# A change to a kernel

A Trainium2 kernel in Tile for eight cores. Each change is traced through the code before it is run; then its result is given, and at the end why.

## The inputs

From the reference program:

~~~python
D_MODEL = 2048
BATCH = 1
SEQ = 256
DEPTH = 2
POOL_WIDTH = D_MODEL // 2
POOL_WINDOWS = (2, 4, 8, 16)
POOL_GROUP = POOL_WIDTH // len(POOL_WINDOWS)
HEAD_DIM = 128
N_HEADS = (D_MODEL - POOL_WIDTH) // HEAD_DIM
N_KV = 2
GROUP_SIZE = N_HEADS // N_KV
ATT_WIDTH = N_HEADS * HEAD_DIM
KV_WIDTH = N_KV * HEAD_DIM
CMP_LEN = 32
CMP_STRIDE = 16
SLC_LEN = 64
SLC_TOPK = 16
WIN = 512
Q_BLOCK = 128
SLC_Q_CHUNK = 32
D_FF = -(-8 * D_MODEL // (3 * 256)) * 256
IN_COLS = POOL_WIDTH + ATT_WIDTH + 6 * KV_WIDTH + 3 * N_HEADS
NORM_EPS = 1e-6
NEG_INF = -1e30
FORCE_BONUS = 1e3
kernel_name = "hymba_pool_nsa_alibi_adaln_block"
_drawn_inputs = setup_float32
def setup_float32(seed: int = 0) -> dict:
    key = jax.random.key(0)
    ks = jax.random.split(key, 17)
    f32 = jnp.float32
    nrm = lambda k, shape, s: jax.random.normal(k, shape, f32) * s
    L = DEPTH
    return {
        "x": nrm(ks[0], (BATCH, SEQ, D_MODEL), 1.0),
        "c": nrm(ks[1], (BATCH, D_MODEL), 1.0),
        "w_ada": nrm(ks[2], (L, D_MODEL, 6 * D_MODEL), 0.5 * D_MODEL ** -0.5),
        "b_ada": nrm(ks[3], (L, 6 * D_MODEL), 0.02),
        "norm_g": 1.0 + nrm(ks[4], (L, 2, D_MODEL), 0.05),
        "w_in": nrm(ks[5], (L, D_MODEL, IN_COLS), D_MODEL ** -0.5),
        "q_gain": 1.0 + nrm(ks[6], (L, HEAD_DIM), 0.05),
        "k_gain": 1.0 + nrm(ks[7], (L, 3, HEAD_DIM), 0.05),
        "pe_cmp": nrm(ks[8], (L, 2, CMP_LEN, HEAD_DIM), 0.5),
        "w_cmp1": nrm(ks[9], (L, 2, CMP_LEN * HEAD_DIM, HEAD_DIM), (CMP_LEN * HEAD_DIM) ** -0.5),
        "w_cmp2": nrm(ks[10], (L, 2, HEAD_DIM, HEAD_DIM), HEAD_DIM ** -0.5),
        "w_pool": nrm(ks[11], (L, len(POOL_WINDOWS), POOL_GROUP, POOL_GROUP), POOL_GROUP ** -0.5),
        "pool_scale": 1.0 + nrm(ks[12], (L, POOL_WIDTH), 0.05),
        "w_out": nrm(ks[13], (L, D_MODEL, D_MODEL), D_MODEL ** -0.5),
        "w_gate_up": nrm(ks[14], (L, D_MODEL, 2 * D_FF), D_MODEL ** -0.5),
        "w_down": nrm(ks[15], (L, D_FF, D_MODEL), D_FF ** -0.5),
    }
def setup_float32(seed=0):
    import zlib
    import numpy as np
    out = dict(_drawn_inputs(seed))
    spreads = {}
    factors = {'q_gain': 8.0, 'k_gain': 8.0, 'pool_scale': 4.175}
    for name, (base, spread) in spreads.items():
        noise = np.random.default_rng([zlib.crc32(name.encode()), seed]).standard_normal(out[name].shape)
        drawn = base * np.exp(spread * noise) if base else spread * noise
        out[name] = __import__('jax').numpy.asarray(drawn.astype(out[name].dtype))
    for name, factor in factors.items():
        out[name] = (out[name] * factor).astype(out[name].dtype)
    return out
def setup_inputs():
    return {k: jnp.asarray(v).astype(jnp.bfloat16) for k, v in setup_float32(0).items()}
~~~

## The kernel

This version passes the check below. Parts that the changes do not touch are left out, as marked.

~~~python
import numpy as np
import ml_dtypes
import concourse.bass as bass
from concourse import mybir
ALL = ("core_a", "core_b", "hbm")
AF = mybir.ActivationFunctionType
OP = mybir.AluOpType
AX = mybir.AxisListType
BF = mybir.dt.bfloat16
F32 = mybir.dt.float32
GROUPS = [list(range(8))]
T, D, L = 256, 2048, 2
FF = 704
EPS = 1e-6
NEG = -1e30
BLOCKS = [[0], [1]]
WINDOW_BYTES = 850_000
def input_shard_spec():
    return {
        "x": (None, None, ALL),
        "norm_g": (None, None, ALL),
        "w_out": (None, None, ALL),
        "w_down": (None, ALL, None),
        "w_pool": (None, ("core_a", "core_b"), None, "hbm"),
        "pool_scale": (None, ALL),
        "w_cmp1": (None, "core_b", None, None),
        "pe_cmp": (None, "core_b", None, None),
    }
# ... lines 29 to 62 left out
def kernel(tc, ins, outs):
# ... lines 64 to 71 left out
    SYNC = mybir.DependencyInfo(mybir.DependencyClass.Sync, mybir.DependencyReason.DATA)
    stream = []
    def wdma(out_ap, in_ap, cost=1.0):
        d = nc.sync.dma_start(out=out_ap, in_=in_ap)
        n = 2 * cost
        for e in out_ap.shape:
            n *= e
        after = 0
        for prev, pn in reversed(stream):
            if after + n > WINDOW_BYTES:
                tc.add_manual_dep(d.ins, prev.ins.name, SYNC, reason="weight stream window")
                break
            after += pn
        stream.append((d, n))
        return d
# ... lines 87 to 90 left out
    cst = tc.sbuf_pool(name="cst", bufs=1)
    wp = tc.sbuf_pool(name="wp", bufs=1)
# ... lines 93 to 95 left out
    with cst as cst, wp as wp, ap_ as act, ps_acc as ps_acc, ps_sm as ps_sm:
        def acc(shape, dt=F32):
            return ps_acc.tile(shape, dt, name="acc", tag="acc")
        def small(shape, dt=F32):
            return ps_sm.tile(shape, dt, name="smps", tag="smps")
        vr = cst.tile([58, 128], BF, name="vr")
        cols = cst.tile([128, 16], F32, name="cols")
        xa = cst.tile([128, 2, 256], BF, name="xa")
        identb = cst.tile([128, 128], BF, name="identb")
        ident = cst.tile([128, 128], F32, name="ident")
# ... lines 106 to 113 left out
        def pid_loads():
            for l in range(L):
                nc.sync.dma_start(
                    out=vr[16 + 12 * l : 28 + 12 * l, :],
                    in_=ins["b_ada"][l : l + 1, :].rearrange("o (j c e) -> (o j) c e", j=6, c=8)[:, bass.ds(pid, 1), :].rearrange(
                        "j c (f p) -> j (c f) p", p=128
                    ),
                )
            nc.sync.dma_start(out=cols[:], in_=cols_d[bass.ds(pid, 1)].rearrange("o p n -> p (o n)"))
        ones = cst.tile([128, 1], BF, name="ones")
        nc.vector.memset(ones[:], 1.0)
        W = [dict() for _ in range(L)]
        def load_ada(l, j):
            t = wp.tile([128, 16, 256], BF, name=f"ada{j}", tag=f"ada{j % 3}")
            src = ins["w_ada"][l, :, bass.ds(pid * 256 + j * 2048, 256)].rearrange("(k p) n -> p k n", p=128)
            for k0, k1 in ((0, 6), (6, 11), (11, 16)):
                wdma(t[:, k0:k1], src[:, k0:k1])
            W[l]["ada", j] = t
        def col(l, o, n):
            return ins["w_in"][l][:, bass.ds(o, n)].rearrange("(k p) n -> p k n", p=128)
        def load_kv(l):
            hg = wp.tile([128, 16, 88], BF, name="w_hg")
            wdma(hg[:, :, 0:64], col(l, (rr // 2) * 256 + gg * 128 + (rr % 2) * 64 + 2048, 64), 2.0)
            wdma(hg[:, :, 64:88], ins["w_in"][l][:, 3584:3608].rearrange("(k p) n -> p k n", p=128), 2.0)
            mn = wp.tile([128, 16, 128], BF, name="w_mn")
            for h in (0, 8):
                wdma(mn[:, h : h + 8], col(l, rr * 256 + gg * 128 + 2560, 128)[:, h : h + 8], 2.0)
            c1 = wp.tile([64, 32, 128], BF, name="w_c1")
            c1s = ins["w_cmp1"][l, 0].rearrange("(l h d) n -> h d l n", l=32, h=2)[bass.ds(rr % 2, 1)].rearrange("h d l n -> d (h l) n")
            for h in (0, 16):
                wdma(c1[:, h : h + 16], c1s[:, h : h + 16], 2.0)
            W[l].update(hg=hg, mn=mn, c1=c1)
        def load_qu(l):
            wq = wp.tile([128, 16, 128], BF, name="w_q")
            for h in (0, 8):
                wdma(wq[:, h : h + 8], col(l, pid * 128 + 1024, 128)[:, h : h + 8], 2.0)
            wu = wp.tile([128, 16, 256], BF, name="w_u")
            wdma(wu[:, 0:8], col(l, (pid // 2) * 256, 256)[:, 0:8])
            wdma(wu[:, 8:16], col(l, (pid // 2) * 256, 256)[:, 8:16])
            c2 = wp.tile([128, 2, 128], BF, name="w_c2")
            wdma(c2[:], ins["w_cmp2"][l].rearrange("i p n -> p i n"))
            wpl = wp.tile([128, 2, 128], BF, name="w_pl")
            wdma(wpl[:], ins["w_pool"][l, 0].rearrange("(k p) n -> p k n", p=128))
            W[l].update(q=wq, u=wu, c2=c2, pl=wpl)
        def load_out(l):
            wo = wp.tile([128, 16, 256], BF, name="w_o")
            src = ins["w_out"][l].rearrange("(k p) n -> p k n", p=128)
            wdma(wo[:, 0:8], src[:, 0:8])
            wdma(wo[:, 8:16], src[:, 8:16])
            W[l]["o"] = wo
        def load_gu(l):
            ts = {}
            for c0, cn, cw in ((0, 256, 256), (256, 448, 512)):
                for h in range(2):
                    t = wp.tile([128, 8, 2, cw], BF, name=f"w_gu{c0}_{h}")
                    for k in range(0, 8, 2):
                        kk = h * 8 + k
                        s = ins["w_gate_up"][l, kk * 128 : (kk + 2) * 128, :].rearrange("(k p) (s c n) -> p k s c n", p=128, s=2, c=8)
                        for q in range(2):
                            wdma(t[:, k : k + 2, q, 0:cn], s[:, :, q, bass.ds(pid, 1), c0 : c0 + cn].rearrange("p k c n -> p k (c n)"))
                    ts[c0, h] = t
            W[l]["gu"] = ts
        def load_down(l):
            ts = []
            last = LAST[l]
            wdma(last[0:64, :], ins["w_down"][l, 640:704, :])
            for q in range(4):
                t = wp.tile([128, 5, 512], BF, name=f"w_d{q}")
                src = ins["w_down"][l, 0:640, q * 512 : q * 512 + 512].rearrange("(k p) n -> p k n", p=128)
                wdma(t[:, 0:3], src[:, 0:3])
                wdma(t[:, 3:5], src[:, 3:5])
                ts.append(t)
            W[l]["d"] = (ts, last)
        LAST = [cst.tile([128, 2048], BF, name=f"w_dl{l}") for l in range(L)]
        AT = []
        for b, blk in enumerate(BLOCKS):
            AT.append(cst.tile([128, 6, 128 * len(blk)], BF, name=f"A{b}"))
            nc.gpsimd.memset(AT[b][64:128, 5, :], 0.0)
        for l in range(L):
            nc.gpsimd.memset(LAST[l][64:128, :], 0.0)
        for l in range(L):
            load_ada(l, 0)
            if l == 0:
                pid_loads()
            load_ada(l, 1)
            if l == 0:
                pe_raw = cst.tile([64, 64], BF, name="pe_raw")
# ... lines 201 to 205 left out
                alibi = cst.tile([128, 2, 272], BF, name="alibi")
                ptab = cst.tile([128, 3, 128], BF, name="ptab")
# ... lines 208 to 211 left out
                wdma(ptab[:], pool_d[bass.ds(pid // 2, 1)].rearrange("o p t n -> p (o t) n"))
            load_ada(l, 2)
            load_out(l)
            load_ada(l, 3)
            load_ada(l, 4)
            load_gu(l)
            load_down(l)
            load_ada(l, 5)
        vps = small([128, 58], BF)
        nc.tensor.transpose(vps[:], vr[:], identb[0:58, 0:58])
        vc = cst.tile([128, 58], F32, name="vc")
        nc.vector.tensor_copy(vc[:], vps[:])
        th = cst.tile([128, 16], F32, name="cth")
        nc.scalar.activation(th[:], vc[:, 0:16], AF.Tanh, scale=0.5)
        cs = cst.tile([128, 16], F32, name="cs")
        nc.vector.scalar_tensor_tensor(out=cs[:], in0=th[:], scalar=1.0, in1=vc[:, 0:16], op0=OP.add, op1=OP.mult)
        cond = cst.tile([128, 16], BF, name="cond")
        nc.vector.tensor_scalar(out=cond[:], in0=cs[:], scalar1=0.5, scalar2=None, op0=OP.mult)
        qg = cst.tile([128, 2], F32, name="qg")
        nc.vector.tensor_scalar(out=qg[:], in0=vc[:, 48:50], scalar1=128.0**-0.5, scalar2=None, op0=OP.mult)
        mg = cst.tile([128, 2], F32, name="mg")
        for l in range(L):
# ... lines 234 to 238 left out
        peT = cst.tile([64, 64], BF, name="peT")
# ... lines 240 to 243 left out
        X = []
        for b, blk in enumerate(BLOCKS):
            n = 128 * len(blk)
            xt = act.tile([128, 2, n], F32, name=f"x{b}_0")
            nc.vector.tensor_copy(xt[:], xps[:, :, blk[0] * 128 : blk[0] * 128 + n])
            X.append(xt)
        MOD = [dict() for _ in range(L)]
        def ada(l, j):
            w = W[l]["ada", j]
            p = small([128, 2])
            for ft in range(2):
                for k in range(16):
                    nc.tensor.matmul(p[:, ft : ft + 1], lhsT=w[:, k, ft * 128 : ft * 128 + 128], rhs=cond[:, k : k + 1], start=k == 0, stop=k == 15)
            m = cst.tile([128, 2], F32, name=f"mod{l}_{j}")
            c0 = 16 + 12 * l + 2 * j
            nc.vector.tensor_tensor(out=m[:], in0=p[:], in1=vc[:, c0 : c0 + 2], op=OP.add)
            if j in (1, 4):
                g0 = 40 + 4 * l + (0 if j == 1 else 2)
                nc.vector.scalar_tensor_tensor(out=m[:], in0=m[:], scalar=1.0, in1=vc[:, g0 : g0 + 2], op0=OP.add, op1=OP.mult)
            if j == 5:
                nc.vector.tensor_scalar(out=m[:], in0=m[:], scalar1=0.5, scalar2=None, op0=OP.mult)
            MOD[l][j] = m
        def gather(dst, src):
            with tc.collective(replica_groups=GROUPS, shared_outs=[dst], sems=1) as cc:
                (recv,) = cc.sems
                inc = cc.remote_dma_broadcast_einops(
                    dst.bitcast(mybir.dt.uint16), src.bitcast(mybir.dt.uint16), remote_sem=recv, repeat="R p f -> S p R f")
                cc.wait_inc(recv, inc, acquire=[dst])
        def alltoall(dst, src):
            with tc.collective(replica_groups=GROUPS, shared_outs=[dst], sems=1) as cc:
                (recv,) = cc.sems
                inc = cc.remote_dma_broadcast_einops(dst, src, remote_sem=recv, rearrange="R p S f -> S p R f")
                cc.wait_inc(recv, inc, acquire=[dst])
        def rsq(p, m, scale, expo, nm):
            n = p.shape[0]
            t = act.tile([n, m], F32, name=f"{nm}_ms")
            nc.vector.tensor_scalar(out=t[:], in0=p, scalar1=scale, scalar2=EPS, op0=OP.mult, op1=OP.add)
            o = act.tile([n, m], F32, name=f"{nm}_rs")
            nc.gpsimd.tensor_tensor(out=o[:], in0=t[:], in1=expo, op=OP.pow)
            return o
        def bcast(r, blk_n, nm, psum=None):
            p = small([128, 128 * blk_n])
            for i in range(blk_n):
                nc.tensor.matmul(p[:, i * 128 : i * 128 + 128], lhsT=r[:, i : i + 1].to_broadcast([128, 128]), rhs=ident[:], start=True, stop=True)
            return p
        def norm_send(l, b, which):
            nb = len(BLOCKS[b])
            n = 128 * nb
            xt = X[b]
            w = 2 * (n + 1)
            wt = w + 2 * nb
            snd = act.tile([128, wt], BF, name=f"snd{b}")
            sv = snd[:, 0:w].rearrange("p (f n) -> p f n", f=2)
            gp, sh = MOD[l][1 if which == 0 else 4], MOD[l][0 if which == 0 else 3]
            sq = act.tile([128, 2, n], BF, name=f"xsq{b}")
            nc.scalar.activation(sq[:], xt[:], AF.Square)
            p = small([128, nb])
            for i in range(nb):
                for ft in range(2):
                    nc.tensor.matmul(p[:, i : i + 1], lhsT=sq[:, ft, i * 128 : i * 128 + 128], rhs=ones[:], start=ft == 0, stop=ft == 1)
            for ft in range(2):
                nc.vector.tensor_scalar(out=sv[:, ft, 0:n], in0=xt[:, ft, :], scalar1=gp[:, ft : ft + 1], scalar2=None, op0=OP.mult)
            nc.vector.tensor_copy(sv[:, :, n : n + 1], sh[:].rearrange("p (f o) -> p f o", o=1))
            nc.vector.tensor_copy(snd[:, w:wt].bitcast(F32), p[:])
            rcv = act.tile([128, 8, wt], BF, name=f"rcv{which}_{b}", tag=f"rcv_{b}")
            gather(rcv[:], snd[:])
            R[b] = rcv
        def rstd(b, which):
            nb = len(BLOCKS[b])
            n = 128 * nb
            rcv = R[b]
            w = 2 * (n + 1)
            ss = act.tile([128, nb], F32, name=f"ss{b}")
            nc.vector.tensor_reduce(out=ss[:], in_=rcv[:, :, w : w + 2 * nb].bitcast(F32).rearrange("p r t -> p t r"), axis=AX.X, op=OP.add)
            r = rsq(ss[:], nb, 1.0 / D, cols[:, 6 : 6 + nb], f"x{b}")
            yield
            bp = bcast(r, nb, "x")
            bc = act.tile([128, n], F32, name=f"rbc{which}_{b}", tag=f"rbc_{b}")
            nc.scalar.copy(bc[:], bp[:])
            BC[b] = bc
        def ktile(rcv, k, n):
            r, ft = k // 2, k % 2
            return rcv[:, r, ft * (n + 1) : ft * (n + 1) + n + 1]
        def proj_mm(b, lhs, m):
            n = 128 * len(BLOCKS[b])
            p = acc([128, n + 1])
            for k in range(16):
                nc.tensor.matmul(p[0:m, :], lhsT=lhs(k), rhs=ktile(R[b], k, n), start=k == 0, stop=k == 15)
            return p
        def proj_ev(b, p, m, nm):
            n = 128 * len(BLOCKS[b])
            bias = act.tile([128, 1], F32, name=f"{nm}_b{b}")
            nc.vector.tensor_copy(bias[0:m], p[0:m, n : n + 1])
            t = act.tile([128, n], F32, name=f"{nm}_t{b}", tag=f"{dict(u0='hg', u1='mn').get(nm, nm)}_t{b}")
            nc.vector.tensor_tensor(out=t[0:m], in0=p[0:m, 0:n], in1=BC[b][0:m, :], op=OP.mult)
            return t, bias
        def headnorm(t, bias, b, gain, expo, dst, nm):
            nb = len(BLOCKS[b])
            n = 128 * nb
            sq = act.tile([128, n], BF, name=f"{nm}_sq{b}")
            nc.scalar.activation(sq[:], t[:], AF.Square, bias=bias[:])
            yield
            p = small([128, nb])
            for i in range(nb):
                nc.tensor.matmul(p[:, i : i + 1], lhsT=sq[:, i * 128 : i * 128 + 128], rhs=ones[:], start=True, stop=True)
            r = rsq(p[:], nb, 1.0 / 128, expo, f"{nm}{b}")
            m = t
            nc.vector.tensor_scalar(out=m[:], in0=t[:], scalar1=bias[:], scalar2=None, op0=OP.add)
            yield
            bp = bcast(r, nb, nm)
            nc.vector.scalar_tensor_tensor(out=dst, in0=m[:], scalar=gain, in1=bp[:], op0=OP.mult, op1=OP.mult)
        def pe_bias(l):
            if l == 0:
                peps = small([64, 64], BF)
                nc.tensor.transpose(peps[:], pe_raw[:], identb[0:64, 0:64])
                nc.vector.tensor_copy(peT[:], peps[:])
            p = small([128, 1])
            for i in range(32):
                nc.tensor.matmul(p[:], lhsT=W[l]["c1"][:, i, :], rhs=peT[:, 32 * l + i : 32 * l + i + 1], start=i == 0, stop=i == 31)
            t = act.tile([128, 1], F32, name="hidpe")
            nc.vector.tensor_copy(t[:], p[:])
            KV[l]["hidpe"] = t
        KV = [dict() for _ in range(L)]
        R, BC = {}, {}
        def dims(b):
            n = 128 * len(BLOCKS[b])
            if len(BLOCKS) == 1:
                return n, 0, 15
            return (n, 0, 7) if b == 0 else (n, 7, 15)
        def kv_stage(l, b):
            n, jl, jh = dims(b)
            nb = n // 128
            t0 = BLOCKS[b][0] * 128
            nj = jh - jl
            kvw = n + 32
            kch = KV[l]["kch"]
            snd = act.tile([128, kvw], BF, name=f"kvs{b}")
            if 2 * nj < 32:
                nc.gpsimd.memset(snd[:, n + 2 * nj : kvw], 0.0)
            rs = rstd(b, 0)
            next(rs)
            ph = proj_mm(b, lambda k: W[l]["hg"][:, k, :], 88)
            pm = proj_mm(b, lambda k: W[l]["mn"][:, k, :], 128)
            for _ in rs:
                pass
            tm, bm = proj_ev(b, pm, 128, "mn")
            hn = headnorm(tm, bm, b, mg[:, l : l + 1], expo2[:, 0:nb], snd[:, 0:n], "mn")
            next(hn)
            t, bias = proj_ev(b, ph, 88, "hg")
            nc.scalar.activation(kch[:, t0 : t0 + n], t[0:64, :], AF.Identity, bias=bias[0:64])
            yield
            next(hn)
            if KV[l].get("hidpe") is None:
                pe_bias(l)
            hp = small([128, nj])
# ... lines 399 to 402 left out
            nc.vector.tensor_scalar(
                out=snd[:, n : n + 2 * nj].bitcast(F32), in0=hp[:], scalar1=KV[l]["hidpe"][:], scalar2=0.5, op0=OP.add, op1=OP.mult
            )
            gr = act.tile([128, n], F32, name=f"gr{b}")
            nc.vector.tensor_scalar(out=gr[64:88, :], in0=t[64:88, :], scalar1=bias[64:88], scalar2=None, op0=OP.add)
            yield
            for _ in hn:
                pass
            rk = act.tile([128, 8, kvw], BF, name=f"rkv{b}")
            gather(rk[:], snd[:])
            KV[l]["rk", b] = rk
            gp = small([128, nb, 3])
            for i in range(nb):
                nc.tensor.matmul(gp[:, i, :], lhsT=gr[64:88, i * 128 : i * 128 + 128], rhs=cols[64:88, 8:11], start=True, stop=True)
            gt = act.tile([128, nb, 3], F32, name=f"gt{b}")
            nc.scalar.activation(gt[:], gp[:], AF.Tanh, scale=0.5)
            gates = act.tile([128, nb, 3], F32, name=f"gates{b}")
            nc.vector.tensor_scalar(out=gates[:], in0=gt[:], scalar1=1.0, scalar2=0.5, op0=OP.add, op1=OP.mult)
            if BLOCKS[b][0] == 0:
                nc.vector.tensor_scalar(out=gates[:, 0, 0:1], in0=gates[:, 0, 0:1], scalar1=cols[:, 4:5], scalar2=None, op0=OP.mult)
            KV[l]["gates", b] = gates
        def qu_stage(l, b):
            nb = len(BLOCKS[b])
            n = 128 * nb
            s2 = act.tile([128, 2 * n], BF, name=f"s2_{b}")
            KV[l]["s2", b] = s2
            pq = proj_mm(b, lambda k: W[l]["q"][:, k, :], 128)
            tq, bq = proj_ev(b, pq, 128, "q")
            qT = act.tile([128, n], BF, name=f"qT{b}")
            KV[l]["qT", b] = qT
            hn = headnorm(tq, bq, b, qg[:, l : l + 1], cols[:, 6 : 6 + nb], qT[:], "q")
            next(hn)
            yield
            pu0 = proj_mm(b, lambda k: W[l]["u"][:, k, 0:128], 128)
            next(hn)
            uT = act.tile([128, 2, n], BF, name=f"uT{b}")
            tu, bu = proj_ev(b, pu0, 128, "u0")
            nc.scalar.activation(uT[:, 0, :], tu[:], AF.Identity, bias=bu[:])
            yield
            pu1 = proj_mm(b, lambda k: W[l]["u"][:, k, 128:256], 128)
            for _ in hn:
                pass
            tu, bu = proj_ev(b, pu1, 128, "u1")
            nc.scalar.activation(uT[:, 1, :], tu[:], AF.Identity, bias=bu[:])
            yield
# ... lines 448 to 451 left out
            z = act.tile([128, nb, 128], BF, name=f"z{b}")
            nc.scalar.copy(z[:], zp[:])
            KV[l]["z", b] = z
            yield
            pp = small([128, n])
            for i, tt in enumerate(BLOCKS[b]):
                o = pp[:, i * 128 : i * 128 + 128]
                zt = zfind(l, tt)
                if tt == 0:
                    nc.tensor.matmul(o, lhsT=zt, rhs=ptab[:, 0, :], start=True, stop=True)
                else:
                    nc.tensor.matmul(o, lhsT=zfind(l, 0), rhs=ptab[:, 1, :], start=True, stop=False)
                    nc.tensor.matmul(o, lhsT=zt, rhs=ptab[:, 2, :], start=False, stop=True)
            nc.vector.tensor_scalar(out=s2[:, 0:n], in0=pp[:], scalar1=vc[:, 56 + l : 57 + l], scalar2=None, op0=OP.mult)
        def zfind(l, tt):
            for b, blk in enumerate(BLOCKS):
                if tt in blk:
                    return KV[l]["z", b][:, blk.index(tt), :]
        def kfind(l, kt):
            for b, blk in enumerate(BLOCKS):
                if kt in blk:
                    return KV[l]["kv", b], KV[l]["v", b], blk.index(kt)
        def attend(l, b):
            n, jl, jh = dims(b)
            nj = jh - jl
            nb = n // 128
            s2, gates, qT, kcT = KV[l]["s2", b], KV[l]["gates", b], KV[l]["qT", b], KV[l]["kcT"]
            rk = KV[l]["rk", b]
            kv = act.tile([128, 4, n + 32], BF, name=f"kvg{b}")
# ... lines 481 to 484 left out
            v = act.tile([128, nb, 2, 128], BF, name=f"v{b}")
            KV[l]["v", b] = v
            hv = kv[:, :, n : n + 2 * nj].bitcast(F32)
            hs = act.tile([128, 2, nj], F32, name=f"hs{b}")
            nc.vector.tensor_tensor(out=hs[:], in0=hv[:, 0:4:2, :], in1=hv[:, 1:4:2, :], op=OP.add)
            th = act.tile([128, 2, nj], F32, name=f"hth{b}")
            nc.scalar.activation(th[:], hs[:], AF.Tanh)
            hb = act.tile([128, 2, nj], BF, name=f"hb{b}")
            nc.vector.scalar_tensor_tensor(out=hb[:], in0=th[:], scalar=1.0, in1=hs[:], op0=OP.add, op1=OP.mult)
            SP = {}
# ... lines 495 to 509 left out
            NM, SM, PP = {}, {}, {}
            for i, tt in enumerate(BLOCKS[b]):
                NM[i] = act.tile([128, 3], F32, name=f"nm{tt}")
# ... lines 513 to 520 left out
            ksq = act.tile([128, nj], BF, name=f"ksq{b}")
            nc.scalar.activation(ksq[:], kp[:], AF.Square)
            kf = act.tile([128, nj], F32, name=f"kf{b}")
# ... lines 524 to 526 left out
            for i, tt in enumerate(BLOCKS[b]):
                nk = tt + 1
                SM[i] = act.tile([128, 3], F32, name=f"sm{tt}")
                PP[i] = act.tile([128, 2, nk * 128], BF, name=f"P{tt}")
# ... lines 531 to 533 left out
            vcm = act.tile([nj, 128], BF, name=f"vcm{b}")
            nc.vector.tensor_copy(vcm[:], vp[:])
            KV[l]["cmp"].append((vcm, jl, jh))
            yield
            ss_ = small([nj, 1])
# ... lines 539 to 544 left out
            for i, tt in enumerate(BLOCKS[b]):
                nk = tt + 1
                njt = 7 if (len(BLOCKS) == 2 and b == 0) else 15
                cmps = KV[l]["cmp"][: (1 if njt == 7 else None)]
                P, sm, nm = PP[i], SM[i], NM[i]
                cp = small([128, 16])
                nc.tensor.matmul(cp[:, 0:njt], lhsT=identb[:], rhs=alibi[:, tt, 256 : 256 + njt], start=True, stop=False)
                nc.tensor.matmul(cp[:, 0:njt], lhsT=qT[:, i * 128 : i * 128 + 128], rhs=kcT[:, 0:njt], start=False, stop=True)
                nc.vector.tensor_reduce(out=nm[:, 0:1], in_=cp[:, 0:njt], axis=AX.X, op=OP.max, negate=True)
                Pc = act.tile([128, 16], BF, name=f"Pc{tt}")
                nc.scalar.activation(Pc[:, 0:njt], cp[:, 0:njt], AF.Exp, bias=nm[:, 0:1], accum_out=sm[:, 0:1])
                w = act.tile([128, 3], F32, name=f"w{tt}")
                nc.vector.reciprocal(w[:, 1:3], sm[:, 1:3])
                nc.vector.tensor_tensor(out=w[:, 1:3], in0=w[:, 1:3], in1=gates[:, i, 1:3], op=OP.mult)
                for s in range(2):
                    nc.vector.tensor_scalar(out=P[:, s, :], in0=P[:, s, :], scalar1=w[:, 1 + s : 2 + s], scalar2=None, op0=OP.mult)
                nc.vector.reciprocal(w[:, 0:1], sm[:, 0:1])
                nc.vector.tensor_tensor(out=w[:, 0:1], in0=w[:, 0:1], in1=gates[:, i, 0:1], op=OP.mult)
                nc.vector.tensor_scalar(out=Pc[:, 0:njt], in0=Pc[:, 0:njt], scalar1=w[:, 0:1], scalar2=None, op0=OP.mult)
                yield
                tp = small([128, 2 * nk + len(cmps), 128], BF)
                for s in range(2):
                    for kt in range(nk):
# ... lines 568 to 570 left out
                PT = act.tile([128, 2 * nk, 128], BF, name=f"PT{tt}")
                nc.vector.tensor_copy(PT[:], tp[:, 0 : 2 * nk, :])
                PTc = act.tile([16, len(cmps), 128], BF, name=f"PTc{tt}")
# ... lines 574 to 580 left out
                        _, vv, vi = kfind(l, kt)
                        nc.tensor.matmul(op_[:], lhsT=vv[:, vi, s, :], rhs=PT[:, s * nk + kt, :], start=first, stop=False)
                        first = False
                for ci, (vcm_, a0, a1) in enumerate(cmps):
                    nc.tensor.matmul(op_[:], lhsT=vcm_[:], rhs=PTc[0 : a1 - a0, ci, :], start=False, stop=ci == len(cmps) - 1)
                nc.scalar.copy(s2[:, n + i * 128 : n + i * 128 + 128], op_[:])
            rc = act.tile([128, 8, 2 * n], BF, name=f"rc2_{b}", tag=f"b8_{b}")
            gather(rc[:], s2[:])
            KV[l]["rc", b] = rc
        def out_stage(l, b):
            n = 128 * len(BLOCKS[b])
            rc = KV[l]["rc", b]
            p = acc([128, 2, n])
            for ft in range(2):
                for s in range(2):
                    for r in range(8):
                        nc.tensor.matmul(
                            p[:, ft, :],
                            lhsT=W[l]["o"][:, s * 8 + r, ft * 128 : ft * 128 + 128],
                            rhs=rc[:, r, s * n : s * n + n],
                            start=s == 0 and r == 0,
                            stop=s == 1 and r == 7,
                        )
            xn = act.tile([128, 2, n], F32, name=f"x{b}_1")
            g1 = MOD[l][2]
            for ft in range(2):
                nc.vector.scalar_tensor_tensor(out=xn[:, ft, :], in0=p[:, ft, :], scalar=g1[:, ft : ft + 1], in1=X[b][:, ft, :], op0=OP.mult, op1=OP.add)
            X[b] = xn
        def tails(l, h, k):
            t = W[l]["gu"][256, h]
            nc.scalar.copy(t[:, k : k + 4, 0, 448:512], t[:, k : k + 4, 1, 384:448])
        def gu_stage(l, b):
            n = 128 * len(BLOCKS[b])
            A = AT[b]
            KV[l]["A", b] = A
            gu = W[l]["gu"]
            rs = rstd(b, 1)
            next(rs)
            for i in range(6):
                p = acc([128, 2, n + 1])
                m = 128 if i < 5 else 64
                for h in range(2 if i < 5 else 1):
                    for k in range(16):
                        g = gu[0 if i < 2 else 256, k // 8]
                        c0 = i * 128 if i < 2 else i * 128 - 256
                        lhs = g[:, k % 8, h if i < 5 else 0, c0 : c0 + 128]
                        nc.tensor.matmul(p[:, h, :], lhsT=lhs, rhs=ktile(R[b], k, n), start=k == 0, stop=k == 15)
                if i == 0:
                    for _ in rs:
                        pass
                bc = BC[b]
                bb = act.tile([128, 3], F32, name=f"gub{b}", tag=f"gub{b}_{i % 2}")
                gs = act.tile([128, 2, n], F32, name=f"gs{b}", tag=f"gs{b}_{i % 2}")
                if i < 5:
                    nc.vector.tensor_copy(bb[:, 0:2], p[:, :, n])
                    nc.vector.tensor_tensor(out=gs[:], in0=p[:, :, 0:n], in1=bc[:].rearrange("p (o n) -> p o n", o=1).to_broadcast([128, 2, n]), op=OP.mult)
                else:
                    nc.vector.tensor_copy(bb[0:m, 0:1], p[0:m, 0, n : n + 1])
                    nc.vector.tensor_copy(bb[0:m, 1:2], p[64 : 64 + m, 0, n : n + 1])
                    nc.vector.tensor_tensor(out=gs[0:m, 0, :], in0=p[0:m, 0, 0:n], in1=bc[0:m, :], op=OP.mult)
                    nc.vector.tensor_tensor(out=gs[0:m, 1, :], in0=p[64 : 64 + m, 0, 0:n], in1=bc[64 : 64 + m, :], op=OP.mult)
                nc.vector.tensor_scalar(out=bb[0:m, 2:3], in0=bb[0:m, 0:1], scalar1=0.5, scalar2=None, op0=OP.mult)
                th = act.tile([128, n], F32, name=f"th{b}", tag=f"th{b}_{i % 2}")
                nc.scalar.activation(th[0:m], gs[0:m, 0, :], AF.Tanh, scale=0.5, bias=bb[0:m, 2:3])
                gb = act.tile([128, n], F32, name=f"gb{b}", tag=f"gb{b}_{i % 2}")
                nc.scalar.activation(gb[0:m], gs[0:m, 0, :], AF.Identity, bias=bb[0:m, 0:1])
                if b == 0 and 2 <= i < 4:
                    tails(l, i - 2, 0)
                    tails(l, i - 2, 4)
                yield
                nc.vector.scalar_tensor_tensor(out=th[0:m], in0=th[0:m], scalar=1.0, in1=gb[0:m], op0=OP.add, op1=OP.mult)
                nc.vector.scalar_tensor_tensor(out=A[0:m, i, :], in0=gs[0:m, 1, :], scalar=bb[0:m, 1:2], in1=th[0:m], op0=OP.add, op1=OP.mult)
        def down_stage(l, b):
            n = 128 * len(BLOCKS[b])
            A = KV[l]["A", b]
            snd = act.tile([128, 8, 2 * n], BF, name=f"ys{b}", tag=f"b8_{b}")
            d, last = W[l]["d"]
            for s in range(8):
                p = acc([128, 2 * n])
                for ft in range(2):
                    for k in range(6):
                        c0 = s * 256 + ft * 128
                        lhs = d[c0 // 512][:, k, c0 % 512 : c0 % 512 + 128] if k < 5 else last[:, c0 : c0 + 128]
                        nc.tensor.matmul(p[:, ft * n : ft * n + n], lhsT=lhs, rhs=A[:, k, :], start=k == 0, stop=k == 5)
                if s % 2:
                    nc.scalar.copy(snd[:, s, :], p[:])
                else:
                    nc.vector.tensor_copy(snd[:, s, :], p[:])
                if s % 2:
                    yield
            rc = act.tile([128, 8, 2 * n], BF, name=f"yr{b}")
            alltoall(rc[:], snd[:])
            KV[l]["yr", b] = rc
        def sum_stage(l, b):
            n = 128 * len(BLOCKS[b])
            rc = KV[l]["yr", b]
            p = acc([128, 2 * n])
            for r in range(8):
                nc.tensor.matmul(p[:], lhsT=identb[:], rhs=rc[:, r, :], start=r == 0, stop=r == 7)
            xn = act.tile([128, 2, n], F32, name=f"x{b}_0")
            g2 = MOD[l][5]
            for ft in range(2):
                nc.vector.scalar_tensor_tensor(
                    out=xn[:, ft, :], in0=p[:, ft * n : ft * n + n], scalar=g2[:, ft : ft + 1], in1=X[b][:, ft, :], op0=OP.mult, op1=OP.add
                )
            X[b] = xn
        def final(b):
            nb = len(BLOCKS[b])
            snd = act.tile([128, nb, 256], BF, name=f"fs{b}", tag=f"b8_{b}")
            for i in range(nb):
                p = small([128, 256])
                for ft in range(2):
                    nc.tensor.transpose(p[:, ft * 128 : ft * 128 + 128], X[b][:, ft, i * 128 : i * 128 + 128], ident[:])
                nc.vector.tensor_copy(snd[:, i, :], p[:])
            rc = act.tile([128, 8, nb * 256], BF, name=f"fr{b}", tag=f"yr{b}")
            gather(rc[:], snd[:].rearrange("p t f -> p (t f)"))
            FIN[b] = rc
        FIN = {}
        def store(b):
            for i, tt in enumerate(BLOCKS[b]):
                eng = nc.sync if b % 2 == 0 else nc.scalar
                eng.dma_start(
                    out=out[0, tt * 128 : tt * 128 + 128, :].rearrange("p (r f) -> p r f", r=8),
                    in_=FIN[b][:, :, i * 256 : i * 256 + 256],
                )
        expo2 = cst.tile([128, 2], F32, name="expo2")
        for i in range(2):
            nc.vector.tensor_copy(expo2[:, i : i + 1], cols[:, 0:1])
        def run(g, n=1000):
            for _ in range(n):
                try:
                    next(g)
                except StopIteration:
                    return
        def go(seq, **gens):
            for w in seq.split():
                if w[0] in "0123456789":
                    ada(int(w[0]), int(w[1]))
                elif w in gens and callable(gens[w]):
                    gens[w]()
                else:
                    try:
                        next(gens[w])
                    except StopIteration:
                        pass
            for g in gens.values():
                if not callable(g):
                    run(g)
        E = mybir.EngineType
        with tc.manual_schedule(engines={E.PE, E.DVE, E.Activation, E.Pool}):
            ada(0, 0)
            ada(0, 1)
            norm_send(0, 0, 0)
            norm_send(0, 1, 0)
            G = {}
            for l in range(L):
                KV[l]["kch"] = act.tile([64, 256], BF, name="kch")
                KV[l]["kcT"] = act.tile([128, 16], BF, name="kcT")
                KV[l]["cmp"] = []
                A = dict(kA=kv_stage(l, 0), qA=qu_stage(l, 0), aA=attend(l, 0))
                B = dict(kB=kv_stage(l, 1), qB=qu_stage(l, 1), aB=attend(l, 1))
                F = dict(
                    oA=lambda: (out_stage(l, 0), norm_send(l, 0, 1)),
                    oB=lambda: (out_stage(l, 1), norm_send(l, 1, 1)),
                )
                gA, gB, dA, dB = gu_stage(l, 0), gu_stage(l, 1), down_stage(l, 0), down_stage(l, 1)
                if l == 0:
                    go(
                        "kA kB kA kB kA kB qA qB qA qB qA qB qA qB qA qB "
                        "02 aA aA aB aA aB aA aB aA aB aA aB aB 03 04 oA oB ",
                        **A, **B, **F,
                    )
                    run(gA, 2)
                    run(gB, 2)
                    run(gA)
                    run(dA)
                    ada(0, 5)
                    ada(1, 0)
                    run(gB, 2)
                    ada(1, 1)
                    sum_stage(0, 0)
                    norm_send(1, 0, 0)
                    run(gB)
                    pe_bias(1)
                    G["dB"] = dB
                else:
                    go(
                        "kA qA dP kA qA kA dP dP dP dP dP qA qA qA 12 aA aA 13 aA sP aA aA aA "
                        "kB qB kB qB kB 14 oA qB qB qB gA aB gA aB gA aB gA aB gA aB gA aB gA "
                        "dA dA oB dA dA dA",
                        **A, **B, **F, gA=gA, dA=dA, dP=G["dB"], sP=lambda: (sum_stage(0, 1), norm_send(1, 1, 0)),
                    )
                    ada(1, 5)
                    go(
                        "gB gB gB gB sA gB gB gB dB",
                        gB=gB, sA=lambda: (sum_stage(l, 0), final(0)), dB=dB,
                    )
                    sum_stage(l, 1)
                    final(1)
            store(0)
            store(1)
~~~

## The check

Each version is built for the chip and then run in the instruction-level simulator with its race detector on. The run must end, and the outputs must be finite and agree with the reference within bounds. A version can fail by a data race, a semaphore race, a deadlock, NaN or inf, wrong values, a read of memory that it has not written, or a refusal by the build. The simulator fills memory that was never written with NaN and refuses most reads of bytes that still belong to an earlier tile. Tile gives a tile its slot at its first write; tiles of one tag take their slots in the order in which the code first writes them, while other ready work may be reordered; a deadlock over slots is found when the kernel is built.

## Change 1, to the kernel above

~~~diff
--- before.py
+++ after.py
@@ -175,7 +175,8 @@
             W[l]["gu"] = ts
         def load_down(l):
             ts = []
-            last = LAST[l]
+            last = wp.tile([128, 2048], BF, name="w_dl")
+            (nc.gpsimd if l == 0 else nc.vector).memset(last[64:128, :], 0.0)
             wdma(last[0:64, :], ins["w_down"][l, 640:704, :])
             for q in range(4):
                 t = wp.tile([128, 5, 512], BF, name=f"w_d{q}")
@@ -184,13 +185,10 @@
                 wdma(t[:, 3:5], src[:, 3:5])
                 ts.append(t)
             W[l]["d"] = (ts, last)
-        LAST = [cst.tile([128, 2048], BF, name=f"w_dl{l}") for l in range(L)]
         AT = []
         for b, blk in enumerate(BLOCKS):
             AT.append(cst.tile([128, 6, 128 * len(blk)], BF, name=f"A{b}"))
             nc.gpsimd.memset(AT[b][64:128, 5, :], 0.0)
-        for l in range(L):
-            nc.gpsimd.memset(LAST[l][64:128, :], 0.0)
         for l in range(L):
             load_ada(l, 0)
             if l == 0:
@@ -215,7 +213,8 @@
             load_ada(l, 3)
             load_ada(l, 4)
             load_gu(l)
-            load_down(l)
+            if l == 0:
+                load_down(l)
             load_ada(l, 5)
         vps = small([128, 58], BF)
         nc.tensor.transpose(vps[:], vr[:], identb[0:58, 0:58])
@@ -263,17 +262,43 @@
             if j == 5:
                 nc.vector.tensor_scalar(out=m[:], in0=m[:], scalar1=0.5, scalar2=None, op0=OP.mult)
             MOD[l][j] = m
-        def gather(dst, src):
-            with tc.collective(replica_groups=GROUPS, shared_outs=[dst], sems=1) as cc:
-                (recv,) = cc.sems
-                inc = cc.remote_dma_broadcast_einops(
-                    dst.bitcast(mybir.dt.uint16), src.bitcast(mybir.dt.uint16), remote_sem=recv, repeat="R p f -> S p R f")
-                cc.wait_inc(recv, inc, acquire=[dst])
-        def alltoall(dst, src):
-            with tc.collective(replica_groups=GROUPS, shared_outs=[dst], sems=1) as cc:
-                (recv,) = cc.sems
-                inc = cc.remote_dma_broadcast_einops(dst, src, remote_sem=recv, rearrange="R p S f -> S p R f")
-                cc.wait_inc(recv, inc, acquire=[dst])
+        SHAPE = dict(
+            r0=("rcv0", lambda n: 2 * (n + 1) + n // 64),
+            r1=("rcv1", lambda n: 2 * (n + 1) + n // 64),
+            kv=("rkv", lambda n: n + 32),
+            rc=("b8", lambda n: 2 * n),
+            yr=("yr", lambda n: 2 * n),
+            fr=("rcv0", lambda n: 2 * n),
+        )
+        BLK = {}
+        def open_block(*keys):
+            close_block()
+            dst = []
+            for nm, b in keys:
+                tag, w = SHAPE[nm]
+                dst.append(act.tile([128, 8, w(128 * len(BLOCKS[b]))], BF, name=f"{nm}_{b}", tag=f"{tag}_{b}"))
+            ctx = tc.collective(replica_groups=GROUPS, shared_outs=[d[:] for d in dst], sems=len(keys))
+            cc = ctx.__enter__()
+            BLK["ctx"], BLK["cc"] = ctx, cc
+            for k, d, sem in zip(keys, dst, cc.sems):
+                BLK[k] = (d, sem)
+        def close_block():
+            ctx = BLK.pop("ctx", None)
+            if ctx is not None:
+                ctx.__exit__(None, None, None)
+        def gather(key, src):
+            dst, sem = BLK.pop(key)
+            cc = BLK["cc"]
+            inc = cc.remote_dma_broadcast_einops(
+                dst[:].bitcast(mybir.dt.uint16), src.bitcast(mybir.dt.uint16), remote_sem=sem, repeat="R p f -> S p R f")
+            cc.wait_inc(sem, inc, acquire=[dst[:]])
+            return dst
+        def alltoall(key, src):
+            dst, sem = BLK.pop(key)
+            cc = BLK["cc"]
+            inc = cc.remote_dma_broadcast_einops(dst[:], src, remote_sem=sem, rearrange="R p S f -> S p R f")
+            cc.wait_inc(sem, inc, acquire=[dst[:]])
+            return dst
         def rsq(p, m, scale, expo, nm):
             n = p.shape[0]
             t = act.tile([n, m], F32, name=f"{nm}_ms")
@@ -305,9 +330,7 @@
                 nc.vector.tensor_scalar(out=sv[:, ft, 0:n], in0=xt[:, ft, :], scalar1=gp[:, ft : ft + 1], scalar2=None, op0=OP.mult)
             nc.vector.tensor_copy(sv[:, :, n : n + 1], sh[:].rearrange("p (f o) -> p f o", o=1))
             nc.vector.tensor_copy(snd[:, w:wt].bitcast(F32), p[:])
-            rcv = act.tile([128, 8, wt], BF, name=f"rcv{which}_{b}", tag=f"rcv_{b}")
-            gather(rcv[:], snd[:])
-            R[b] = rcv
+            R[b] = gather((f"r{which}", b), snd[:])
         def rstd(b, which):
             nb = len(BLOCKS[b])
             n = 128 * nb
@@ -334,7 +357,7 @@
             n = 128 * len(BLOCKS[b])
             bias = act.tile([128, 1], F32, name=f"{nm}_b{b}")
             nc.vector.tensor_copy(bias[0:m], p[0:m, n : n + 1])
-            t = act.tile([128, n], F32, name=f"{nm}_t{b}", tag=f"{dict(u0='hg', u1='mn').get(nm, nm)}_t{b}")
+            t = act.tile([128, n], F32, name=f"{nm}_t{b}", tag={"u0": f"hg_t{b}", "u1": f"mn_t{b}", "q": f"gs{b}_0"}.get(nm, f"{nm}_t{b}"))
             nc.vector.tensor_tensor(out=t[0:m], in0=p[0:m, 0:n], in1=BC[b][0:m, :], op=OP.mult)
             return t, bias
         def headnorm(t, bias, b, gain, expo, dst, nm):
@@ -408,9 +431,7 @@
             yield
             for _ in hn:
                 pass
-            rk = act.tile([128, 8, kvw], BF, name=f"rkv{b}")
-            gather(rk[:], snd[:])
-            KV[l]["rk", b] = rk
+            KV[l]["rk", b] = gather(("kv", b), snd[:])
             gp = small([128, nb, 3])
             for i in range(nb):
                 nc.tensor.matmul(gp[:, i, :], lhsT=gr[64:88, i * 128 : i * 128 + 128], rhs=cols[64:88, 8:11], start=True, stop=True)
@@ -584,9 +605,7 @@
                 for ci, (vcm_, a0, a1) in enumerate(cmps):
                     nc.tensor.matmul(op_[:], lhsT=vcm_[:], rhs=PTc[0 : a1 - a0, ci, :], start=False, stop=ci == len(cmps) - 1)
                 nc.scalar.copy(s2[:, n + i * 128 : n + i * 128 + 128], op_[:])
-            rc = act.tile([128, 8, 2 * n], BF, name=f"rc2_{b}", tag=f"b8_{b}")
-            gather(rc[:], s2[:])
-            KV[l]["rc", b] = rc
+            KV[l]["rc", b] = gather(("rc", b), s2[:])
         def out_stage(l, b):
             n = 128 * len(BLOCKS[b])
             rc = KV[l]["rc", b]
@@ -642,7 +661,7 @@
                 nc.vector.tensor_scalar(out=bb[0:m, 2:3], in0=bb[0:m, 0:1], scalar1=0.5, scalar2=None, op0=OP.mult)
                 th = act.tile([128, n], F32, name=f"th{b}", tag=f"th{b}_{i % 2}")
                 nc.scalar.activation(th[0:m], gs[0:m, 0, :], AF.Tanh, scale=0.5, bias=bb[0:m, 2:3])
-                gb = act.tile([128, n], F32, name=f"gb{b}", tag=f"gb{b}_{i % 2}")
+                gb = gs[:, 0, :]
                 nc.scalar.activation(gb[0:m], gs[0:m, 0, :], AF.Identity, bias=bb[0:m, 0:1])
                 if b == 0 and 2 <= i < 4:
                     tails(l, i - 2, 0)
@@ -668,9 +687,7 @@
                     nc.vector.tensor_copy(snd[:, s, :], p[:])
                 if s % 2:
                     yield
-            rc = act.tile([128, 8, 2 * n], BF, name=f"yr{b}")
-            alltoall(rc[:], snd[:])
-            KV[l]["yr", b] = rc
+            KV[l]["yr", b] = alltoall(("yr", b), snd[:])
         def sum_stage(l, b):
             n = 128 * len(BLOCKS[b])
             rc = KV[l]["yr", b]
@@ -692,9 +709,7 @@
                 for ft in range(2):
                     nc.tensor.transpose(p[:, ft * 128 : ft * 128 + 128], X[b][:, ft, i * 128 : i * 128 + 128], ident[:])
                 nc.vector.tensor_copy(snd[:, i, :], p[:])
-            rc = act.tile([128, 8, nb * 256], BF, name=f"fr{b}", tag=f"yr{b}")
-            gather(rc[:], snd[:].rearrange("p t f -> p (t f)"))
-            FIN[b] = rc
+            FIN[b] = gather(("fr", b), snd[:].rearrange("p t f -> p (t f)"))
         FIN = {}
         def store(b):
             for i, tt in enumerate(BLOCKS[b]):
@@ -728,6 +743,7 @@
                     run(g)
         E = mybir.EngineType
         with tc.manual_schedule(engines={E.PE, E.DVE, E.Activation, E.Pool}):
+            open_block(("r0", 0), ("r0", 1), ("kv", 0), ("kv", 1), ("rc", 0), ("rc", 1), ("r1", 0), ("r1", 1))
             ada(0, 0)
             ada(0, 1)
             norm_send(0, 0, 0)
@@ -746,10 +762,13 @@
                 gA, gB, dA, dB = gu_stage(l, 0), gu_stage(l, 1), down_stage(l, 0), down_stage(l, 1)
                 if l == 0:
                     go(
-                        "kA kB kA kB kA kB qA qB qA qB qA qB qA qB qA qB "
-                        "02 aA aA aB aA aB aA aB aA aB aA aB aB 03 04 oA oB ",
-                        **A, **B, **F,
+                        "kA kB kA kB kA kB qA qB qA qA aA qB aA qA qB aA qA aA qB 02 aA qB aB aA aB aB 03 aB oA aB aB 04 n oB",
+                        **A, **B,
+                        n=lambda: norm_send(l, 0, 1),
+                        oA=lambda: out_stage(l, 0),
+                        oB=lambda: (out_stage(l, 1), norm_send(l, 1, 1)),
                     )
+                    open_block(("yr", 0), ("r0", 0), ("kv", 0))
                     run(gA, 2)
                     run(gB, 2)
                     run(gA)
@@ -765,10 +784,14 @@
                     G["dB"] = dB
                 else:
                     go(
-                        "kA qA dP kA qA kA dP dP dP dP dP qA qA qA 12 aA aA 13 aA sP aA aA aA "
-                        "kB qB kB qB kB 14 oA qB qB qB gA aB gA aB gA aB gA aB gA aB gA aB gA "
-                        "dA dA oB dA dA dA",
+                        "kA qA dP kA qA kA OP dP dP dP dP dP LD qA qA qA 12 aA aA 13 aA sP aA aA aA "
+                        "kB qB kB qB kB 14 oA OQ qB qB qB gA aB gA aB gA aB gA aB gA aB gA aB gA "
+                        "dA dA oB OR dA dA dA",
                         **A, **B, **F, gA=gA, dA=dA, dP=G["dB"], sP=lambda: (sum_stage(0, 1), norm_send(1, 1, 0)),
+                        OP=lambda: open_block(("yr", 1), ("r0", 1), ("rc", 0), ("kv", 1), ("r1", 0)),
+                        OQ=lambda: open_block(("rc", 1), ("r1", 1)),
+                        OR=lambda: open_block(("yr", 0), ("fr", 0), ("yr", 1), ("fr", 1)),
+                        LD=lambda: load_down(1),
                     )
                     ada(1, 5)
                     go(
@@ -777,5 +800,6 @@
                     )
                     sum_stage(l, 1)
                     final(1)
+                    close_block()
             store(0)
             store(1)
~~~

### Trace

1. Hunks in order.
 - `load_down`: `last` moves from two `cst` tiles to one `wp` tag `w_dl`; the memset is on gpsimd for l=0 and vector for l=1.
 - `LAST` and its memsets go.
 - Load loop: only `load_down(0)` remains; `load_down(1)` moves to token `LD`.
 - `gather`/`alltoall` take keys; `open_block`, `close_block` and `SHAPE` hold destinations and semaphores for several transfers.
 - Callers in `norm_send`, `kv_stage`, `attend`, `down_stage` and `final` change. `rcv` splits into `rcv0`/`rcv1`; `fr` moves to tag `rcv0`.
 - `q`'s `t` takes tag `gs{b}_0`; `gb` becomes `gs[:, 0, :]`.
 - Two `go` strings change; blocks open at the start, before layer 0's `gA`, and at `OP`, `OQ`, `OR`.

2. `w_dl`. Is every byte that `last[:, c0:c0+128]` reads written? The memset covers rows 64:128 and `wdma(last[0:64, :], ...)` covers rows 0:64, both on the same tile. The range 64:128 starts at partition 64 and the tile is bf16 in SBUF, legal for both engines. Layer 1's first write needs layer 0's readers finished. These are dA (`run(dA)`) and dB, which is `dP`. `down_stage` yields at s=1,3,5,7, so its fifth call sends. One `dP` precedes `OP` and five follow; the sixth overall meets StopIteration. `LD` comes after them, so the vector memset waits only for earlier PE work. `W[1]["d"]` is set at `LD`, before layer 1's first `dA`. Closed.

3. Can the moved loads lock the stream? The first wdma of `load_down(1)` has n=2·64·2048=262144. Going back over ada(1,5): pieces of 327680, 327680 and 393216 bytes. The test is 262144, then 589824, then 917504 > 850000, so it depends on the first piece of ada(1,5). That tile has tag `ada2`, freed by `12`, which stands after `LD`. Does anything between `LD` and `12` need layer 1's down weights? Only `qA qA qA`. The first consumer is `dA`, after `14`. The vector memset does not wait for the DMA. ada(1,5) no longer has down pieces in front of it, only gu(1), freed by layer 0's gB. No cycle.

4. Block keys, by hand.
 - Block 1: r0 ×2, kv ×2, rc ×2, r1 ×2. Layer 0 pops r0 in the two `norm_send(0,b,0)`, kv in the third `kA`/`kB` (two yields in the printed `kv_stage`), rc at the ends of attend, r1 in `n` and `oB`. Eight.
 - Block 2: yr0 at the end of `run(dA)`, r0_0 in `norm_send(1,0,0)`, kv0 at the third `kA`, immediately before `OP`. Three.
 - Block 3: yr1 in the fifth `dP`, r0_1 in `sP`, rc0 in aA, kv1 in the third `kB`, r1_0 in `oA`, followed by `OQ`. Five.
 - Block 4: rc1 in aB, r1_1 in `oB`, followed by `OR`. Two.
 - Block 5: dA has two calls before `OR` and three after, so yr0 is popped inside; then fr0 in `sA`, yr1 in dB, fr1 in `final(1)`, then `close_block()`. Four.
 Each key has its own semaphore through `zip(keys, dst, cc.sems)` and is waited once with its own `inc`. No two transfers in a block share one. Attend's yields are partly left out; both old and new layer-0 strings hold six `aA` and six `aB`, so the count of calls is preserved.

5. If a block announces all destinations ready on opening, is any still in use by work after the opening?
 - Block 2: yr_0 fresh; rcv0_0 and rkv_0 were read by finished layer-0 stages.
 - Block 3: b8_0 held ys0, sent in block 2; rcv1_0's reader gA is finished; rcv0_1 and rkv_1 are finished; yr_1 fresh.
 - Block 4: b8_1 held ys1, sent by `dP` in block 3; rcv1_1 was read by layer 0's gB, finished.
 - Block 5: yr_0 and yr_1 were consumed by the two layer-0 sums; rcv0_0 and rcv0_1 by layer 1's kv and qu stages, finished.
 All former users precede the opening, so no core must pass a later point before it can be ready. This is also why `rcv` had to split: block 1 holds r0 and r1 together. Tag order on b8_0 is rc, ys, rc, ys, fs; with either first-write point no other b8 tile falls between an opening and its gather.

6. Shapes. `norm_send` has wt = 2(n+1)+2nb = 260; `SHAPE` gives 258+128//64 = 260. kv is 160 against `kvw` 160; rc, yr and fr are 256 against 2n. Equal. `ktile` and `rstd` read the same columns.

7. Layer 0's new string. `qA` appears five times and `qB` five, which matches four printed yields plus the end. qT is finished in the third qA (`for _ in hn`), before the first `aA`. `s2[:, 0:n]` is written in the fifth, before aA's sixth call sends s2. The fifth qB needs `zfind(l, 0)`, set in the fourth qA: earlier. The first `aB` follows five `aA`, so `cmp` order and v of block 0 precede. `oA` reads MOD 2, after `02`; `n` reads MOD 3 and 4, after `03` and `04`. The qu parts consume each PSUM tile within the call that makes it, so they hold no printed `smps` across a yield; the old string held two attends interleaved. Attend's left-out tiles cannot be judged further.

8. `gb = gs[:, 0, :]`. Does the in-place write spoil a reader? The Tanh reads `gs[0:m, 0, :]` first, then Identity overwrites it on ScalarE; the Trainium skill gives that queue as strict FIFO, and Tile tracks the tile besides. The last DVE op reads `gs[0:m, 1, :]`, disjoint. `th` is another tile. The value is the same as before.

9. Tag `gs{b}_0` for q: [128,n] F32 in a slot of [128,2,n]. `tq` serves until the third qu call. Layer 1's qA precedes gA, and qB precedes gB; layer 0's gu stages are fully run first. Sequential, closed.

10. Space. Growth: rcv 2·4160 = +8320. Cuts: w_dl −4096, gb 4·512 = −2048, q 2·512 = −1024. Net +1152 bytes per partition. Printed totals: wp 134912, cst about 8224, act about 69700, roughly 212830 of the roughly 212992 that the Trainium skill's SBUF page gives as usable. Padding and left-out tiles make this uncertain in both directions, and the total cannot be formed exactly. It stays the main doubt.

11. PSUM: no tag or shape changed. `store` reads `FIN[b]`, the fr tile, after its `wait_inc`.

12. Weighing: no key is missing, no destination is reused early, and no read lacks a writer. The one possible fault is a refusal for space, with 1152 bytes more than a version that fitted; the three cuts are aimed at this. The riskiest new access is the remote write into the recycled rcv0 and b8 slots, closed by each `open_block` standing after their last readers. Forecast: it passes.

Verdict before the run: it passes the check (chance of passing: 75 in 100).

### Result

The version passed the check.

## Why change 1 passed

A near version read memory that it had not written, or went out of bounds:

~~~text
concourse.bass_interp.WorkerFailure: Worker process crashed during simulation: 1 (exit code 1), 2 (exit code 1), 3 (exit code 1), 4 (exit code 1), 5 (exit code 1), 6 (exit code 1), 7 (exit code 1), 8 (exit code 1)
Worker 1 raised RuntimeError: Attempt to read data for sbuf tensor qT0_744 (id: 118) accessed memory that's uninitialized
(The other workers' errors are in this exception's `raised`, and on stderr.)
~~~

From that version to this one:

~~~diff
--- before.py
+++ after.py
@@ -763,5 +763,5 @@
                 if l == 0:
                     go(
-                        "kA kB kA kB kA kB qA qB qA aA qA aA qB qA aA qA aA qB 02 aA qB qB aB aA aB aB 03 aB oA aB aB 04 n oB",
+                        "kA kB kA kB kA kB qA qB qA qA aA qB aA qA qB aA qA aA qB 02 aA qB aB aA aB aB 03 aB oA aB aB 04 n oB",
                         **A, **B,
                         n=lambda: norm_send(l, 0, 1),
~~~

The most breakable place is layer 0's rewritten call string, where attend of block 0 starts among the qu calls. `qT` gets its bytes only from the last statement of `headnorm`, with `dst=qT[:]`. `qu_stage` reaches it through `for _ in hn:` in its third call; the first call ends after one `next(hn)`, the second after another.

The passing string has `qA qB qA qA aA`: three `qA`, then the first `aA`. The near version has `qA qB qA aA qA aA`, so its first `aA` came after two `qA`. The message names `qT0`, read uninitialized. In that string the third `qA` stands before the second `aA`, so the early read must lie in attend's first call, and there in its left-out lines, since no printed line before attend's first printed `yield` reads `qT`. The printed code and the message decide this: a read issued before its writer finds nothing to wait for. In the kernel before the change, all five `qA` came before any `aA`.

The blocks hold too. Each pop happens within its open block (8, 3, 5, 2 and 4 keys), each key has its own semaphore, and the former readers of every recycled destination are issued before the `open_block` that takes it. Splitting the `rcv` tag lets the first block hold `r0` and `r1` together.

On a chip. No chip run of this version is shown, and a pass in the simulator leaves that open.

The trace in hindsight. The forecast was right. 

Step 7 decided it: "qT is finished in the third qA" before the first `aA`, which is the order the near version broke. It did not say which attend call reads `qT`, because those lines are left out; the message, read with the near version's string, supplies that. Steps 4 and 5 close the block bookkeeping.

Recounted and equal: 917504 in step 3, 260 in step 6, 134912 and +1152 in step 10. The result settles the space doubt of step 10, whose act total could not count the left-out tiles, and for the simulator the doubt about attend's left-out tiles in step 7.

To carry over, when a new call string starts one generator among another's calls, count the calls that producer has had before the consumer's call that first reads the shared tile, and check that the statement writing the shared tile lies in one of them, not merely that the tile's name has been stored.
